# A change to a kernel

A Trainium2 kernel in raw Bass. Each change is traced through the code before it is run; then its result is given, and at the end why.

## The inputs

From the reference program:

~~~python
D_MODEL = 1024
BATCH = 1
SEQ = 256
DEPTH = 1
DEC_BATCH = 1
DEC_SEQ = 32
PAST_LEN = 512
CHUNK = 64
Q_BLOCK = 128
D_INNER = 2 * D_MODEL
SSM_HEAD_DIM = 64
SSM_HEADS = D_INNER // SSM_HEAD_DIM
SSM_GROUPS = 8
HEADS_PER_GROUP = SSM_HEADS // SSM_GROUPS
SSM_STATE = 128
CONV_WIDTH = 4
CONV_DIM = D_INNER + 2 * SSM_GROUPS * SSM_STATE
MLA_HEADS = 16
QK_NOPE = 128
QK_ROPE = 64
V_HEAD = 128
Q_RANK = 512
KV_RANK = 512
ROPE_THETA = 10000.0
ATTN_SCALE = (QK_NOPE + QK_ROPE) ** -0.5
D_FF = 4 * D_MODEL
RMS_EPS = 1e-6
LN_EPS = 1e-5
ALPHA = (2 * DEPTH) ** 0.25
BETA = (8 * DEPTH) ** -0.25
IN_SPLITS = [2 * D_MODEL,
             2 * D_MODEL + D_INNER,
             2 * D_MODEL + D_INNER + CONV_DIM,
             2 * D_MODEL + D_INNER + CONV_DIM + SSM_HEADS,
             2 * D_MODEL + D_INNER + CONV_DIM + SSM_HEADS + Q_RANK]
IN_COLS = 2 * D_MODEL + D_INNER + CONV_DIM + SSM_HEADS + Q_RANK + KV_RANK + QK_ROPE
~~~

The reference program's inputs, by name, type and shape:

~~~text
x_prompt: float32 [1, 256, 1024]
x_sample: float32 [1, 32, 1024]
cache_ckv: float32 [1, 1, 512, 512]
cache_kpe: float32 [1, 1, 512, 64]
state_ssm: float32 [1, 1, 32, 64, 128]
state_conv: float32 [1, 1, 3, 4096]
w_in: float32 [1, 1024, 9312]
b_gate: float32 [1, 2048]
conv_w: float32 [1, 4, 4096]
conv_b: float32 [1, 4096]
dt_bias: float32 [1, 32]
a_log: float32 [1, 32]
d_skip: float32 [1, 32]
ssm_norm_g: float32 [1, 2048]
w_ssm_proj: float32 [1, 2048, 1024]
q_norm_g: float32 [1, 512]
w_q_b: float32 [1, 512, 3072]
kv_norm_g: float32 [1, 512]
w_uk: float32 [1, 512, 16, 128]
w_uv: float32 [1, 512, 16, 128]
w_mla_proj: float32 [1, 2048, 1024]
w_out: float32 [1, 1024, 1024]
ln1_g: float32 [1, 1024]
ln1_b: float32 [1, 1024]
w_up: float32 [1, 1024, 4096]
w_down: float32 [1, 4096, 1024]
ln2_g: float32 [1, 1024]
ln2_b: float32 [1, 1024]
~~~

## The kernel

This version passes the check below. Parts that the changes do not touch are left out, as marked.

~~~python
from contextlib import ExitStack
import concourse.bass as bass
from concourse import mybir
F32 = mybir.dt.float32
F32R = mybir.dt.float32r
ALU = mybir.AluOpType
ACT = mybir.ActivationFunctionType
AX = mybir.AxisListType.X
P = 128
D_MODEL = 1024
SEQ, DEC_SEQ, PAST = 256, 32, 512
T = SEQ + DEC_SEQ
# ... lines 13 to 16 left out
HEADS, NOPE, ROPE, VDIM = 16, 128, 64, 128
HALF = ROPE // 2
RANK = 512
# ... lines 20 to 25 left out
RB = RANK // P
XB = D_INNER // P
CB = CONV_DIM // P
FB = D_FF // P
KEYS = PAST + DEC_SEQ
# ... lines 31 to 42 left out
ROUNDS = HEADS // 4
# ... lines 44 to 64 left out
C_ID, C_ONE, C_TRI, C_MASK, C_COS, C_SIN, C_ALL = 0, 128, 416, 544, 928, 1216, 1504
X_FIRST = 4
X_ROUND = (CB - X_FIRST) // ROUNDS
# ... lines 68 to 114 left out
def layer_program(nc, wst, xT, misc, vecs, consts, ukT, cacheT, cacheK, kpeT, stateS, stateC,
                  o_y, o_ckv, o_kpe, o_ssm, o_conv):
    ctx = ExitStack()
    with ctx:
        base = (nc.sbuf_base + 31) // 32 * 32
        end = [0]
        def at(name, shape, off, dt=F32):
            n = 4
            for s in shape[1:]:
                n *= s
            assert base + off + n <= nc.sbuf_usable_end, (name, off, n)
            end[0] = off + n
            return nc.alloc_sbuf_tensor_at(name, shape, dt, offset=base + off)
        def after(name, shape, dt=F32):
            return at(name, shape, (end[0] + 31) // 32 * 32, dt)
# ... lines 130 to 153 left out
        yn = at("yn", [P, CB, CW], Z_XC, F32R)
        Z_O = here()
        o = after("o", [P, HEADS, T])
        o_l = at("o_l", [P, HEADS, T], Z_O, F32R)
        Z_A = here()
        x0 = at("x0", [P, KB, T], Z_O)
        wmisc = after("wmisc", [P, KB, 96])
        q_h = at("q_h", [P, RB, T], Z_A, F32R)
# ... lines 162 to 165 left out
        ckvT = after("ckvT", [P, RB, KEYS])
        ckvK = after("ckvK", [P, 5, RANK])
        Z_B = here()
        dt_r = at("dt_r", [HEADS_SSM, T], Z_K)
# ... lines 170 to 178 left out
        assert end[0] <= Z_B
        qksq = at("qksq", [P, 2 * RB, T], Z_B)
# ... lines 181 to 184 left out
        qn4 = at("qn4", [P, 4, T], Z_B)
        qab = after("qab", [P, 2, T])
        qrot = after("qrot", [P, 2, T])
        kh = after("kh", [P, 4, SEQ])
        qz = after("qz", [P, 2, 4, DEC_SEQ])
        side = after("side", [P, 2, RANK])
# ... lines 191 to 201 stand in the diff
        o_h = at("o_h", [P, HEADS, T], Z_A, F32R)
        tz = after("tz", [P, KB, T])
        mixm = after("mixm", [P, KB, T])
        seg = after("seg", [P, 3, HPG, P])
# ... lines 206 to 221 left out
        mix_h = at("mix_h", [P, KB, T], Z_XH, F32R)
        mix_l = after("mix_l", [P, KB, T], F32R)
        h_h = at("h_h", [P, KB, T], Z_XH, F32R)
        h_l = after("h_l", [P, KB, T], F32R)
        ax = at("ax", [P, KB, T], Z_O)
        d1 = after("d1", [P, KB, T])
        d2 = at("d2", [P, KB, T], Z_O)
        ff_h = at("ff_h", [P, FB, T], Z_XC, F32R)
        assert end[0] <= Z_O
        ff_l = at("ff_l", [P, FB, T], Z_A, F32R)
# ... lines 232 to 243 left out
        ps_s = psum("ps_s", [P, 512])
        ps_ss = psum("ps_ss", [P, 512])
        ps_att = [ps_row[:, 0, :], ps_row[:, 1, :], ps_cb[:, :], ps_tr[:, :]]
        ident = con[:, C_ID:C_ID + P]
# ... lines 248 to 257 left out
        def sems(*names):
            return [sem(n) for n in names]
        x_in0, x_in1, misc_in, vec_in, con_in, cst_in = sems(
            "x_in0", "x_in1", "misc_in", "vec_in", "con_in", "cst_in")
        split_hi, split_lo, chunk_used, xh_done, xl_done = sems(
            "split_hi", "split_lo", "chunk_used", "xh_done", "xl_done")
        xp_state, xp_saved, xp_zero, tap3_done, tap_chain, conv_done, silu_done = sems(
            "xp_state", "xp_saved", "xp_zero", "tap3_done", "tap_chain", "conv_done", "silu_done")
        misc_done, dt_pre, m_dve, m_act, acum_ready, acum_split, dend_ready, m_pe, tok_ready = sems(
            "misc_done", "dt_pre", "m_dve", "m_act", "acum_ready", "acum_split", "dend_ready", "m_pe", "tok_ready")
        krot_done, kab_done, kpe_out, setup_done = sems("krot_done", "kab_done", "kpe_out", "setup_done")
        lat_sq, lat_sum, lat_std, lat_rec, lat_n, lat_hi, lat_lo = sems(
# ... lines 270 to 283 stand in the diff
            "tr_done", "tr_free", "xdt_done", "wx_done", "sdec_done", "y_done", "y_free", "yz_done")
        s_done, s_ready, sq_done, ss_done, var_in, std_done, rstd_done, bc_done = sems(
            "s_done", "s_ready", "sq_done", "ss_done", "var_in", "std_done", "rstd_done", "bc_done")
        norm_t, norm_h, norm_lo = sems("norm_t", "norm_h", "norm_lo")
        mix_g, mix_t, mix_hi, mix_lo, ax_in, ax_done = sems(
            "mix_g", "mix_t", "mix_hi", "mix_lo", "ax_in", "ax_done")
        ln_run, ln_sq, ln_pe, ln_d, ln_cm, ln_xb, ln_step, ln_std, ln_w, ln_z, h_hi, h_lo, ah_done = sems(
            "ln_run", "ln_sq", "ln_pe", "ln_d", "ln_cm", "ln_xb", "ln_step", "ln_std", "ln_w", "ln_z", "h_hi", "h_lo",
            "ah_done")
        ff_sq, ff_hi, ff_lo, y_ready, y_out = sems("ff_sq", "ff_hi", "ff_lo", "y_ready", "y_out")
# ... lines 294 to 297 left out
        side_in = [sem(f"side_in{i}") for i in range(2)]
        def wait_used(engine, name):
            engine.wait_ge(chunk_used, SEQ_OF[name] + 1)
        def wait_evac(engine, key):
            engine.wait_ge(acc_free[TURN_OF[key] % 2], TURN_OF[key] // 2 + 1)
# ... lines 303 to 306 left out
        att_last = ("x", fill(ROUNDS - 1, X_ROUND - 1))
        block = ctx.enter_context(nc.Block())
        @block.sync
        def _(sp):
            def load(s):
                if s >= RING:
                    sp.wait_ge(chunk_used, s - RING + 1)
# ... lines 314 to 332 left out
            sp.wait_ge(ckv_out, 16)
# ... lines 334 to 337 left out
        def _(pe):
            def passes(out, w, wl, mh, ml, first, last):
                pe.matmul(out, w, mh, start=first, stop=False)
                pe.matmul(out, w, ml, start=False, stop=False)
                return pe.matmul(out, wl, mh, start=False, stop=last)
# ... lines 343 to 346 left out
            def part(name, k, n=P):
                slot = SEQ_OF[name] % RING
                c = slice(k * n, (k + 1) * n)
                return whi[:, slot, c], wlo[:, slot, c]
# ... lines 351 to 354 left out
            def dense(name, out, rows=x_rows, k0=0, first=True, last=True):
                wait_split(name)
                for k in range(8):
                    mm = passes(out[:, 0:T], *part(name, k), *rows(k0 + k), first and k == 0, last and k == 7)
                return mm.then_inc(chunk_used, 1)
# ... lines 360 to 363 left out
            def lat_sums(j):
                pe.wait_ge(lat_sq, RB * j + RB)
                for k in range(RB):
                    mm = pe.matmul(ps_att[j][:, 0:T], ones, qksq[:, RB * j + k, :], start=k == 0, stop=k == RB - 1)
                mm.then_inc(lat_sum, 1)
# ... lines 369 to 371 left out
            for k in range(KB):
                mm = pe.matmul(ps_ss[0:96, 0:T], wmisc[:, k, :], x0[:, k, :], start=k == 0, stop=k == KB - 1)
            mm.then_inc(misc_done, 1)
# ... lines 375 to 387 left out
            for t, (c0, n) in enumerate(((0, P), (P, P), (SEQ, DEC_SEQ))):
                for j, src in enumerate((dt_v, acum, wend)):
                    pe.transpose(ps_tr[0:n, (3 * t + j) * 32:(3 * t + j + 1) * 32], src[:, c0:c0 + n],
                                 ident[0:32, 0:32])
# ... lines 392 to 394 left out
            for k in range(RB):
                mm = pe.transpose(ps_s[0:DEC_SEQ, k * P:(k + 1) * P], ckvn[:, k, SEQ:T], ident)
            mm.then_inc(ck_pe, 1)
            def q_part(i, c):
                wait_split(("qb", i, c))
                for j in range(2):
                    out = open_turn(("qb", i, c, j))
                    for k in range(RB):
                        mm = passes(out[:, 0:T], *part(("qb", i, c), RB * j + k), q_h[:, k, :], q_l[:, k, :],
                                    k == 0, k == RB - 1)
                    mm.then_inc(chunk_used if j else half_done, 1)
            def k_part(i, c):
                wait_split(("k", i, c))
                out = open_turn(("k", i, c))
                for j in range(2):
                    for k in range(RB):
                        mm = passes(out[:, j * SEQ:(j + 1) * SEQ], *part(("k", i, c), RB * j + k),
                                    ckv_h[:, k, 0:SEQ], ckv_l[:, k, 0:SEQ], k == 0, k == RB - 1)
                mm.then_inc(chunk_used, 1)
            def v_part(i, c):
                wait_split(("v", i, c))
                out = open_turn(("v", i, c))
                for t in range(2):
                    f = slice(t * P, (t + 1) * P)
                    for k in range(RB):
                        hi, lo = part(("v", i, c), k, 2 * P)
                        acc = out[:, t * 2 * P:(t + 1) * 2 * P]
                        pe.matmul(acc, ckv_h[:, k, f], hi, start=k == 0, stop=False)
# ... lines 423 to 434 stand in the diff
                if i:
                    pe.wait_ge(o_evac, 4 * i)
                else:
# ... lines 438 to 440 left out
                for h4 in range(4):
                    for q0, k1, c in blocks:
                        pe.matmul(ps_att[h4][:, c:c + k1], qn4[:, h4, q0:q0 + P], kh[:, h4, 0:k1],
# ... lines 444 to 456 stand in the diff
                pe.wait_ge(cache_in, 32)
                pe.wait_ge(kall_in, 64)
                pe.wait_ge(ckt_cp, 1)
                if i:
                    pe.wait_ge(os_evac, i)
                half = KEYS // 2
                for j, bank in enumerate((ps_s, ps_ss)):
                    keys = slice(j * half, (j + 1) * half)
                    for c in range(RB):
                        pe.matmul(bank[:, 0:half], qlat[:, c, :], ckvT[:, c, keys], start=c == 0, stop=False)
                    for c in range(2):
                        mm = pe.matmul(bank[:, 0:half], qz[:, c, :, :].rearrange("p h q -> p (h q)"),
                                       kall[:, c, keys], start=False, stop=c == 1)
                mm.then_inc(ssc_done, 1)
            def turn_probs(i):
                pe.wait_ge(p_norm, i + 1)
                for h4 in range(4):
                    for j in range(3):
                        mm = pe.transpose(ps_att[h4][:, j * P:(j + 1) * P], prob[:, h4, j * P:(j + 1) * P], ident)
                    mm.then_inc(at_done, 1)
            def turn_sample(i):
                pe.wait_ge(s_norm, i + 1)
                for j in range(5):
                    n = P if j < 4 else DEC_SEQ
                    mm = pe.transpose(ps_s[:, j * P:(j + 1) * P] if j < 4 else ps_ss[0:DEC_SEQ, 0:P],
                                      ssc[:, j * P:j * P + n], ident)
                mm.then_inc(st_done, 1)
            def o_latent(i):
                pe.wait_ge(st_cp, i + 1)
                pe.wait_ge(ck_cp, 1)
                for c in range(RB):
                    for j in range(5):
                        n = P if j < 4 else DEC_SEQ
                        mm = pe.matmul(ps_s[:, c * P:(c + 1) * P], ckvK[0:n, j, c * P:(c + 1) * P], ssT[0:n, j, :],
# ... lines 491 to 504 stand in the diff
                for h4 in range(4):
                    pe.wait_ge(at_cp, 4 * i + h4 + 1)
                    out = ps_att[h4]
                    pe.matmul(out[:, 0:SEQ], vh[:, 0, h4, :], prob[:, h4, 0:SEQ], start=True, stop=False)
                    pe.matmul(out[:, P:SEQ], vh[:, 1, h4, :], prob[:, h4, SEQ:384], start=False,
                              stop=True).then_inc(o_done, 1)
            for i in range(ROUNDS):
                def conv(j):
                    dense(("x", fill(i, j)), open_turn(("x", fill(i, j))))
                pe.wait_ge(lat_lo, 1)
                q_part(i, 2)
                q_part(i, 0)
                q_part(i, 1)
# ... lines 518 to 531 stand in the diff
                conv(2)
                conv(3)
                turn_probs(i)
                turn_sample(i)
                conv(4)
                o_latent(i)
                v_part(i, 0)
# ... lines 539 to 544 stand in the diff
                if g:
                    pe.wait_ge(y_free, g)
                for h4 in range(HPG):
                    out = ps_row[:, h4 // 2, (h4 % 2) * SEQ:(h4 % 2 + 1) * SEQ]
                    head = pick[:, HPG * g + h4:HPG * g + h4 + 1].to_broadcast([2 * HEADS_SSM, P])
                    pe.matmul(out, head, acum_s[:, 0:SEQ], start=True, stop=True)
# ... lines 551 to 555 left out
            def tokens(g, t):
# ... lines 557 to 562 left out
                for j, b in enumerate((2 * g, 2 * g + 1, XB + g)):
                    mm = pe.transpose(ps_tr[0:n, j * P:(j + 1) * P], xc[:, b, c0:c0 + n], ident)
                mm.then_inc(tr_done, 1)
            def cb_products(g):
# ... lines 567 to 569 left out
                pe.matmul(ps_cb[:, 0:SEQ], bm[:, 0:P], cm[:, 0:SEQ], start=True, stop=True)
                pe.matmul(ps_cb[:, SEQ:384], bm[:, P:SEQ], cm[:, P:SEQ], start=True, stop=True)
                pe.matmul(ps_cb[0:DEC_SEQ, 384:384 + DEC_SEQ], bm[:, SC:CW], cm[:, SC:CW],
                          start=True, stop=True).then_inc(cb_done, 1)
            def outputs(g):
# ... lines 575 to 579 left out
                for pair in range(2):
                    def target(e):
                        return ps_row[64 * e:64 * e + 64, pair, :]
                    def feed(e):
                        h4 = 2 * pair + e
                        return h4, slice(64 * h4, 64 * h4 + 64)
# ... lines 586 to 595 left out
                    for e in range(2):
                        h4, hc = feed(e)
                        mm = pe.matmul(target(e)[:, SEQ:T], xdt[0:DEC_SEQ, 2, hc], segs[:, h4, :],
                                       start=False, stop=True)
                mm.then_inc(y_done, 1)
# ... lines 601 to 612 left out
            def square_sums(g):
# ... lines 614 to 617 left out
                pe.matmul(ps_ss[:, 0:T], ones, sqs[:, 1, :], start=False, stop=True).then_inc(ss_done, 1)
            def o_rows(k):
                return o_h[:, k, :], o_l[:, k, :]
            pe.wait_ge(o_evac, HEADS)
            pe.wait_ge(os_evac, ROUNDS)
            pe.wait_ge(acum_split, 2)
            decay_rows(0)
            for g in range(GROUPS):
# ... lines 626 to 640 left out
                if g:
                    pe.wait_ge(o_lo, ROUNDS)
# ... lines 643 to 681 left out
            def first_sum(n):
                pe.wait_ge(ln_run, (3 + 2 + 6) * n + 3)
                pe.matmul(ps_s[:, 0:T], ones, lnt[:, 1, :], start=True, stop=True).then_inc(ln_pe, 1)
            def last_sums(n, d):
# ... lines 686 to 689 left out
                pe.matmul(ps_s[:, 0:T], ones, d[:, 7, :], start=False, stop=True).then_inc(ln_pe, 1)
                pe.wait_ge(ln_sq, 8 * n + 8)
                pe.matmul(ps_ss[:, 0:T], ones, sq[:, 7, :], start=False, stop=True).then_inc(ln_pe, 1)
# ... lines 693 to 703 left out
            for k in range(KB):
                pe.wait_ge(h_lo, k + 1)
                for b in range(2):
                    mm = passes(out[b][:, 0:T], *part(("u", b), k), h_h[:, k, :], h_l[:, k, :], k == 0, k == 7)
                    if k == 7:
                        mm.then_inc(chunk_used, 1)
# ... lines 710 to 723 left out
        def _(act):
            def hi(s):
                if s < CHUNKS:
                    act.wait_ge(raw_loaded[s % RING], 16 * (s // RING + 1))
                    if s >= RING:
                        act.wait_ge(chunk_used, s - RING + 1)
                    act.copy(whi[:, s % RING, :], wraw[:, s % RING, :]).then_inc(split_hi, 1)
            def ahead(name):
                hi(SEQ_OF[name] + LEAD)
            def x_high(j):
                c = slice(4 * j, 4 * j + 4)
                act.copy(xh[:, c, :], x0[:, c, :]).then_inc(xh_done, 1)
# ... lines 736 to 742 left out
            def latent(name, j):
                wait_used(act, name)
                act.activation(qksq[:, j, :], acc_of(name)[:, 0:T], ACT.Square).then_inc(lat_sq, 1)
                act.copy(qk[:, j, :], acc_of(name)[:, 0:T]).then_inc(acc_sem(name), 1)
# ... lines 747 to 751 left out
            def lat_high(j):
                act.wait_ge(lat_n, j + 1)
                act.copy((ckv_h if j else q_h)[:], (ckvn if j else qn)[:]).then_inc(lat_hi, 1)
# ... lines 755 to 772 left out
            def conv_in(b):
# ... lines 774 to 781 left out
                act.copy(xp[:, u, 4:260], acc_of(name)[:, 0:SEQ]).then_inc(acc_sem(name), 1)
# ... lines 783 to 805 left out
            act.dma_start(o_ckv, ckvn[:]).then_inc(ckv_out, 16)
# ... lines 807 to 811 left out
            def q_copy(i, c, tile, b):
                for j in range(2):
                    key = ("qb", i, c, j)
                    if j:
                        wait_used(act, ("qb", i, c))
                    else:
                        act.wait_ge(half_done, 3 * i + {2: 0, 0: 1, 1: 2}[c] + 1)
                    act.copy(tile[:, b + j, :], acc_of(key)[:, 0:T]).then_inc(acc_sem(key), 1)
            def k_copy(i, c):
                wait_used(act, ("k", i, c))
                act.copy(kh[:, 2 * c:2 * c + 2, :].rearrange("p h k -> p (h k)"),
                         acc_of(("k", i, c))).then_inc(acc_sem(("k", i, c)), 1)
            def v_copy(i, c):
                act.wait_ge(v_ready, 2 * i + c + 1)
                act.copy(vh[:, :, 2 * c:2 * c + 2, :].rearrange("p t h v -> p t (h v)"),
# ... lines 827 to 835 left out
            def sample_exp(i):
                act.wait_ge(samax, i + 1)
                act.activation(ssc[:], ssc[:], ACT.Exp, bias=stat[:, 1, 8:9],
                               accum_out=stat[:, 2, 8:9]).then_inc(saexp, 1)
            def prob_copy(i):
                for h4 in range(4):
                    act.wait_ge(at_done, 4 * i + h4 + 1)
                    act.copy(prob[:, h4, :], ps_att[h4][:, 0:384]).then_inc(at_cp, 1)
            def o_copy(i):
                for h4 in range(4):
                    act.wait_ge(o_done, 4 * i + h4 + 1)
# ... lines 847 to 852 stand in the diff
                def fill_in(j):
                    ahead(("x", fill(i, j)))
# ... lines 855 to 862 stand in the diff
                for c in range(2):
                    ahead(("k", i, c))
                    k_copy(i, c)
                fill_in(0)
# ... lines 867 to 874 left out
                prob_copy(i)
                conv_in(fill(i, 3))
                conv_out_block(fill(i, 2))
                fill_in(4)
# ... lines 879 to 892 stand in the diff
            def decays(g):
                act.wait_ge(seg_done, g + 1)
                act.activation(seg[:], seg[:], ACT.Exp)
                act.activation(segs[:], segs[:], ACT.Exp).then_inc(exp_done, 1)
# ... lines 897 to 915 left out
            def variance(g):
                act.wait_ge(ss_done, g + 1)
                f = slice(32 * (g % 4), 32 * (g % 4) + 32)
                act.copy(rstd[f, g // 4, :], ps_ss[f, 0:T]).then_inc(var_in, 1)
# ... lines 920 to 923 left out
            def norm_high(j):
                act.wait_ge(norm_t, j + 1)
                act.copy(yn[:, 2 * j:2 * j + 2, 0:T], yt[:]).then_inc(norm_h, 1)
            def o_high(r):
                f = slice(4 * r, 4 * r + 4)
                act.wait_ge(o_evac, 4 * r + 4)
                act.wait_ge(os_evac, r + 1)
                act.copy(o_h[:, f, :], o[:, f, :]).then_inc(o_hi, 1)
# ... lines 932 to 1014 left out
            def ff_high(b):
                act.wait_ge(ff_sq, b + 1)
                act.copy(ff_h[:, b, :], ff[:, b % 2, :]).then_inc(ff_hi, 1)
# ... lines 1018 to 1044 left out
        def _(dve):
            stt = dve.scalar_tensor_tensor
            tt = dve.tensor_tensor
            def lo(s):
                if s < CHUNKS:
                    dve.wait_ge(split_hi, s + 1)
                    tt(wlo[:, s % RING, :], wraw[:, s % RING, :], whi[:, s % RING, :].bitcast(F32),
                       ALU.subtract).then_inc(split_lo, 1)
            def ahead(name):
                lo(SEQ_OF[name] + LEAD)
            def x_low(j):
                c = slice(4 * j, 4 * j + 4)
                dve.wait_ge(xh_done, j + 1)
                tt(xl[:, c, :], x0[:, c, :], xh[:, c, :].bitcast(F32), ALU.subtract).then_inc(xl_done, 1)
# ... lines 1059 to 1079 left out
            def lat_low(j):
                dve.wait_ge(lat_hi, j + 1)
                full, high, low = (ckvn, ckv_h, ckv_l) if j else (qn, q_h, q_l)
                tt(low[:], full[:], high[:].bitcast(F32), ALU.subtract).then_inc(lat_lo, 1)
# ... lines 1084 to 1105 left out
            tt(krot[:, 0, :], kt[:, 2, :], kt[:, 3, :], ALU.subtract).then_inc(krot_done, 1)
# ... lines 1107 to 1110 left out
            tt(krot[:, 1, :], kt[:, 2, :], kt[:, 3, :], ALU.add).then_inc(krot_done, 1)
# ... lines 1112 to 1115 left out
            dve.tensor_reduce(hmask[:], ident.rearrange("p (h i) -> p h i", h=4), AX, ALU.add).then_inc(setup_done, 1)
# ... lines 1117 to 1122 left out
            dve.tensor_tensor_scan(acum[:, 0:SEQ], one_row[:, 0:SEQ], dta[:, 0:SEQ], 0.0, ALU.mult,
                                   ALU.add).then_inc(acum_ready, 1)
            dve.tensor_tensor_scan(acum[:, SEQ:T], one_row[:, SEQ:T], dta[:, SEQ:T], 0.0, ALU.mult,
# ... lines 1126 to 1132 left out
            tt(acum_s[HEADS_SSM:2 * HEADS_SSM, :], acum[:], acum_s[0:HEADS_SSM, :].bitcast(F32), ALU.subtract
# ... lines 1134 to 1138 left out
            dve.tensor_scalar(dend[:], ident[0:32, 0:32], small[:, 1:2], None, ALU.mult).then_inc(dend_ready, 1)
# ... lines 1140 to 1148 left out
            def rotate(i):
                wait_evac(dve, ("qb", i, 2, 0))
                wait_evac(dve, ("qb", i, 2, 1))
                if i:
                    dve.wait_ge(o_done, 4 * i)
                    dve.wait_ge(qz_ready, i)
                else:
                    dve.wait_ge(lat_lo, 2)
                tt(rope_t[:, 0:2, :], qab[:], cos.unsqueeze(1).to_broadcast([P, 2, T]), ALU.mult)
                tt(rope_t[:, 2:4, :], qab[:], sin.unsqueeze(1).to_broadcast([P, 2, T]), ALU.mult).then_inc(rope_m, 1)
# ... lines 1159 to 1167 stand in the diff
                    dve.wait_ge(sc_done, 4 * i + h4 + 1)
                    y = stt(prob[:, h4, :], ps_att[h4][:, 0:384], SCALE, mask, ALU.mult, ALU.add)
                y.then_inc(sc_evac, 1)
                dve.wait_ge(sc_evac, i + 1)
# ... lines 1172 to 1175 left out
            def sample_max(i):
                half = KEYS // 2
                dve.wait_ge(ssc_done, i + 1)
                dve.tensor_scalar(ssc[:, 0:half], ps_s[:, 0:half], SCALE, None, ALU.mult)
                dve.tensor_scalar(ssc[:, half:KEYS], ps_ss[:, 0:half], SCALE, None, ALU.mult).then_inc(stat_step, 1)
                dve.wait_ge(stat_step, 5 * i + 2)
                dve.tensor_reduce(stat[:, 0, 8:9], ssc[:], AX, ALU.max).then_inc(stat_step, 1)
# ... lines 1183 to 1193 left out
            def sample_scale(i):
                dve.wait_ge(saexp, i + 1)
                dve.reciprocal(stat[:, 3, 8:9], stat[:, 2, 8:9]).then_inc(stat_step, 1)
                dve.wait_ge(stat_step, 5 * i + 5)
                dve.tensor_scalar(ssc[:], ssc[:], stat[:, 3, 8:9], None, ALU.mult).then_inc(s_norm, 1)
            def sample_copy(i):
# ... lines 1200 to 1209 stand in the diff
                if i == 0:
                    dve.wait_ge(ck_pe, 1)
                    dve.tensor_copy(ckvK[0:DEC_SEQ, 4, :], ps_s[0:DEC_SEQ, :]).then_inc(ck_cp, 1)
                ahead(("qb", i, 0))
                rotate(i)
# ... lines 1215 to 1238 stand in the diff
                ahead(("x", fill(i, 6)))
            def heads(g, rows, t, kind, free):
                return tokv[0:rows, t, kind, HPG * g:HPG * g + 4].unsqueeze(2).to_broadcast([rows, HPG, free])
            def decay_log(g):
                dve.wait_ge(rows_done, g + 1)
                for t in range(2):
                    for h4 in range(HPG):
                        c = (h4 % 2) * SEQ + t * P
                        stt(seg[:, 2 * t, h4, :], ps_row[:, h4 // 2, c:c + P],
                            tokv[:, t, 1, HPG * g + h4:HPG * g + h4 + 1], tri, ALU.subtract, ALU.min)
                tt(seg[:, 1, :, :].rearrange("p (r h) i -> p r h i", r=2),
                   ps_row[:].rearrange("p r (h i) -> p r h i", h=2)[:, :, :, P:SEQ],
                   tokv[:, 0, 1, HPG * g:HPG * g + 4].rearrange("p (r h) -> p r h", r=2).unsqueeze(3)
                   .to_broadcast([P, 2, 2, P]), ALU.subtract)
                dve.wait_ge(erow_done, g + 1)
                tt(segs[:], ps_tr[0:DEC_SEQ, 384:512].rearrange("p (h i) -> p h i", h=HPG),
                   heads(g, DEC_SEQ, 2, 1, DEC_SEQ), ALU.subtract).then_inc(seg_sub, 1)
                dve.wait_ge(seg_sub, g + 1)
                tt(segs[:], segs[:], tri[0:DEC_SEQ, 0:DEC_SEQ].unsqueeze(1).to_broadcast([DEC_SEQ, HPG, DEC_SEQ]),
                   ALU.min).then_inc(seg_done, 1)
            def tokens(g, t):
                n = P if t < 2 else DEC_SEQ
                dve.wait_ge(tr_done, 3 * g + t + 1)
                tt(xdt[0:n, t, :].rearrange("p (h d) -> p h d", h=HPG),
# ... lines 1263 to 1265 left out
            def ending(g, t):
                n = P if t < 2 else DEC_SEQ
                dve.wait_ge(xdt_done, 3 * g + t + 1)
                tt(wx[0:n, t, :].rearrange("p (h d) -> p h d", h=HPG),
                   xdt[0:n, t, :].rearrange("p (h d) -> p h d", h=HPG),
                   heads(g, n, t, 2, 64), ALU.mult).then_inc(wx_done, 1)
            def products(g):
                dve.wait_ge(exp_done, g + 1)
                dve.wait_ge(cb_done, g + 1)
                tt(seg[:], seg[:], ps_cb[:, 0:384].rearrange("p (a i) -> p a i", a=3).unsqueeze(2)
                   .to_broadcast([P, 3, HPG, P]), ALU.mult)
                tt(segs[:], segs[:], ps_cb[0:DEC_SEQ, 384:384 + DEC_SEQ].unsqueeze(1)
                   .to_broadcast([DEC_SEQ, HPG, DEC_SEQ]), ALU.mult).then_inc(m_done, 1)
                tt(c_dec[:], e_row[:], xc[:, XB + GROUPS + g, SC:CW].unsqueeze(1).to_broadcast([P, HPG, DEC_SEQ]),
# ... lines 1280 to 1286 left out
            def gated(g):
# ... lines 1288 to 1297 left out
                tt(xc[:, 2 * g:2 * g + 2, 0:T], ysb[:], zt[:], ALU.mult).then_inc(yz_done, 1)
            def end_state(g):
# ... lines 1300 to 1304 left out
                tt(s_out[:, g % 2, 1, :], s_dec[:], ps_s[:, 2 * P:4 * P], ALU.add).then_inc(s_ready, 1)
# ... lines 1306 to 1316 left out
            def norm_low(j):
                dve.wait_ge(norm_h, j + 1)
                tt(yn[:, yn_slot(2 * j):yn_slot(2 * j) + 2, 0:T], yt[:], yn[:, 2 * j:2 * j + 2, 0:T].bitcast(F32),
                   ALU.subtract).then_inc(norm_lo, 1)
            def o_low(r):
                f = slice(4 * r, 4 * r + 4)
                dve.wait_ge(o_hi, r + 1)
                tt(o_l[:, f, :], o[:, f, :], o_h[:, f, :].bitcast(F32), ALU.subtract).then_inc(o_lo, 1)
# ... lines 1325 to 1387 left out
            def mixed(b):
# ... lines 1389 to 1400 left out
                tt(mixt[:, b % 2, :], mixt[:, b % 2, :], mixm[:, b, :], ALU.add).then_inc(mix_t, 1)
            def mix_low(b):
                dve.wait_ge(mix_hi, b + 1)
                stt(mix_l[:, b, :], mixt[:, b % 2, :], 0.5, mix_h[:, b, :].bitcast(F32), ALU.mult,
                    ALU.subtract).then_inc(mix_lo, 1)
# ... lines 1406 to 1422 left out
            def block_sum(n, src, d, b):
                key = out_key(n, b)
                if b >= 4:
                    dve.wait_ge(ln_cm, n + 1)
                    tt(lxb[:, b % 2, :], src[:, b, :], lnt[:, 0, :], ALU.subtract).then_inc(ln_xb, 1)
# ... lines 1428 to 1431 left out
            def centre(n, d):
                dve.wait_ge(ln_pe, 3 * n + 1)
                dve.tensor_scalar(lnt[:, 0, :], ps_s[:, 0:T], 1.0 / 512, None, ALU.mult).then_inc(ln_cm, 1)
# ... lines 1435 to 1438 left out
            def moments(n, d):
                dve.wait_ge(ln_pe, 3 * n + 2)
                dve.tensor_scalar(lnt[:, 4, :], ps_s[:, 0:T], 1.0 / D_MODEL, None, ALU.mult).then_inc(ln_step, 1)
# ... lines 1442 to 1445 left out
                stt(lnt[:, 5, :], ps_ss[:, 0:T], 1.0 / D_MODEL, lnt[:, 6, :], ALU.mult, ALU.add).then_inc(ln_step, 1)
# ... lines 1447 to 1456 left out
            def h_low(b):
                dve.wait_ge(h_hi, b + 1)
                stt(h_l[:, b, :], d1[:, b, :], v1(V_LN1B + b), h_h[:, b, :].bitcast(F32), ALU.add,
                    ALU.subtract).then_inc(h_lo, 1)
# ... lines 1461 to 1476 left out
            def ff_low(b):
                dve.wait_ge(ff_hi, b + 1)
                tt(ff_l[:, b, :], ff[:, b % 2, :], ff_h[:, b, :].bitcast(F32), ALU.subtract).then_inc(ff_lo, 1)
            for b in range(FB):
# ... lines 1481 to 1485 left out
                tt(ff[:, b % 2, :], rl[:, b % 2, :], rl[:, b % 2, :], ALU.mult).then_inc(ff_sq, 1)
# ... lines 1487 to 1503 left out
        def _(pool):
# ... lines 1505 to 1522 left out
            for q in range(4):
                f = slice(32 * q, 32 * q + 32)
                if q:
                    pool.wait_ge(kab_done, 2 * q)
                pool.tensor_copy(kall[f, :, PAST:KEYS], krot[:, :, SEQ:T]).then_inc(kab_done, 1)
                pool.wait_ge(kab_done, 2 * q + 1)
                pool.tensor_copy(kab[f, :, :], krot[:, :, 0:SEQ]).then_inc(kab_done, 1)
# ... lines 1530 to 1532 left out
            def sample_rows(g):
                if g:
                    pool.wait_ge(rows_done, g)
                pool.tensor_tensor(rows_s[:], acum_s[:, SEQ:T].bitcast(F32).unsqueeze(1).to_broadcast(
# ... lines 1537 to 1539 left out
            pool.wait_ge(setup_done, 1)
            sample_rows(0)
            pool.wait_ge(lat_n, 2)
            pool.wait_ge(tok_ready, 1)
# ... lines 1544 to 1557 stand in the diff
                if i:
                    pool.wait_ge(ssc_done, i)
# ... lines 1560 to 1572 stand in the diff
                if g >= 2:
                    pool.wait_ge(y_done, g - 1)
                    pool.wait_ge(sdec_done, g - 1)
                pool.dma_start(s_in[:, g % 2, :], stateS[g]).then_inc(state_in[g % 2], 16)
# ... lines 1577 to 1592 left out
            def norm_runs(n, d, keys):
# ... lines 1594 to 1624 left out
                for b in range(2, KB):
                    pool.tensor_tensor(d[:, b, :], d[:, b, :], lnt[:, 4, :], ALU.subtract).then_inc(ln_w, 1)
# ... lines 1627 to 1645 left out
def _layout(x, np):
# ... lines 1647 to 1650 left out
    def blocks(w):
# ... lines 1652 to 1668 left out
    qb = f["w_q_b"].reshape(RANK, HEADS, NOPE + ROPE)
# ... lines 1670 to 1697 left out
    return dict(
        wst=wst, xT=xT.reshape(KB, P, T).transpose(1, 0, 2), misc=misc, vecs=vecs, consts=_constants(np),
        ukT=uk.transpose(1, 2, 0), cacheT=cache.T.reshape(RB, P, PAST).transpose(1, 0, 2),
# ... lines 1701 to 1728 left out
~~~

## The check

Each version is built for the chip and then run in the instruction-level simulator with its race detector on. The run must end, and the outputs must be finite and agree with the reference within bounds. A version can fail by a data race, a semaphore race, a deadlock, NaN or inf, wrong values, a read of memory that it has not written, or a refusal by the build. The simulator fills memory that was never written with NaN and refuses most reads of bytes that still belong to an earlier tile.

## Change 1, to the kernel above

~~~diff
--- before.py
+++ after.py
@@ -191,11 +191,11 @@
         prob = after("prob", [P, 4, 384])
         rope_t = at("rope_t", [P, 4, T], end[0] - 4 * 384 * 4)
         vh = at("vh", [P, 2, 4, VDIM], end[0] - 4 * T * 4 + 4 * 384 * 4)
+        side_v = at("side_v", [P, 2, RANK], end[0] - 2 * RANK * 4)
         qlat = after("qlat", [P, RB, P])
-        olat_l = at("olat_l", [P, RB, P], end[0] - RB * P * 4, F32R)
+        olat = at("olat", [P, RB, P], end[0] - RB * P * 4)
         ssc = after("ssc", [P, KEYS])
-        olat_h = at("olat_h", [P, RB, P], end[0] - KEYS * 4, F32R)
-        ssT = at("ssT", [P, 5, P], end[0] - RB * P * 4 + KEYS * 4)
+        ssT = after("ssT", [P, 5, P])
         stat = after("stat", [P, 4, 12])
         xp = after("xp", [P, 2, XW])
         cv = after("cv", [P, 2, CW])
@@ -270,14 +270,14 @@
             "lat_sq", "lat_sum", "lat_std", "lat_rec", "lat_n", "lat_hi", "lat_lo")
         ckv_out, conv_out, ck_pe, ck_cp, ckt_cp, cache_in, kall_in = sems(
             "ckv_out", "conv_out", "ck_pe", "ck_cp", "ckt_cp", "cache_in", "kall_in")
-        half_done, rope_m, rope_done, qz_ready, qlat_done, qlat_cp = sems(
-            "half_done", "rope_m", "rope_done", "qz_ready", "qlat_done", "qlat_cp")
+        half_done, rope_m, rope_done, qz_ready, qnat_done, qnat_cp, qlat_done, qlat_cp = sems(
+            "half_done", "rope_m", "rope_done", "qz_ready", "qnat_done", "qnat_cp", "qlat_done", "qlat_cp")
         sc_done, sc_evac, stat_step, amax, samax, aexp, saexp, p_norm, s_norm = sems(
             "sc_done", "sc_evac", "stat_step", "amax", "samax", "aexp", "saexp", "p_norm", "s_norm")
-        at_done, at_cp, ssc_done, st_done, st_cp, ol_done, ol_hi, ol_lo = sems(
-            "at_done", "at_cp", "ssc_done", "st_done", "st_cp", "ol_done", "ol_hi", "ol_lo")
-        v_ready, o_done, o_evac, os_evac, o_hi, o_lo = sems(
-            "v_ready", "o_done", "o_evac", "os_evac", "o_hi", "o_lo")
+        at_done, at_cp, ssc_done, st_done, st_cp, ol_done, ol_cp = sems(
+            "at_done", "at_cp", "ssc_done", "st_done", "st_cp", "ol_done", "ol_cp")
+        v_ready, o_done, o_evac, os_nat, os_done, os_evac, o_hi, o_lo = sems(
+            "v_ready", "o_done", "o_evac", "os_nat", "os_done", "os_evac", "o_hi", "o_lo")
         rows_made, rows_done, seg_sub, seg_done, erow_done, exp_done, cb_done, m_done, c_done = sems(
             "rows_made", "rows_done", "seg_sub", "seg_done", "erow_done", "exp_done", "cb_done", "m_done", "c_done")
         tr_done, tr_free, xdt_done, wx_done, sdec_done, y_done, y_free, yz_done = sems(
@@ -423,12 +423,21 @@
                         pe.matmul(acc, ckv_h[:, k, f], lo, start=False, stop=False)
                         mm = pe.matmul(acc, ckv_l[:, k, f], hi, start=False, stop=k == RB - 1)
                 mm.then_inc(v_ready, 1)
-            def q_latent(i, h4):
-                wait_evac(pe, ("qb", i, h4 // 2, h4 % 2))
-                pe.wait_ge(side_in[h4 % 2], 16 * (2 * i + h4 // 2 + 1))
+            def q_latent(i):
+                for j in range(2):
+                    pe.wait_ge(side_in[j], 32 * (i + 1))
+                    for c in range(2):
+                        wait_evac(pe, ("qb", i, j, c))
+                for h4 in range(4):
+                    rows = (side_v if h4 // 2 else side)[:, h4 % 2, :]
+                    mm = pe.matmul(ps_s[32 * h4:32 * h4 + 32, :], qn4[:, h4, SEQ:T], rows, start=True, stop=True)
+                mm.then_inc(qnat_done, 1)
+            def turn_q_latent(i):
+                pe.wait_ge(qnat_cp, i + 1)
+                if i:
+                    pe.wait_ge(os_evac, i)
                 for c in range(RB):
-                    mm = pe.matmul(ps_s[:, c * P + 32 * h4:c * P + 32 * h4 + 32], side[:, h4 % 2, c * P:(c + 1) * P],
-                                   qn4[:, h4, SEQ:T], start=True, stop=True)
+                    mm = pe.transpose(ps_ss[:, c * P:(c + 1) * P], ssc[:, c * P:(c + 1) * P], ident)
                 mm.then_inc(qlat_done, 1)
             blocks = ((0, P, 0), (P, SEQ, P))
             def scores(i):
@@ -444,13 +453,14 @@
                                   start=q0 == 0, stop=False)
                 pe.wait_ge(rope_done, i + 1)
                 pe.wait_ge(kab_done, 8)
-                for h4 in range(4):
-                    f = slice(32 * h4, 32 * h4 + 32)
-                    for q0, k1, c in blocks:
-                        for half in range(2):
+                for q0, k1, c in blocks:
+                    for half in range(2):
+                        for h4 in range(4):
+                            f = slice(32 * h4, 32 * h4 + 32)
                             mm = pe.matmul(ps_att[h4][:, c:c + k1], qrot[f, half, q0:q0 + P], kab[f, half, 0:k1],
                                            start=False, stop=q0 > 0 and half == 1)
-                    mm.then_inc(sc_done, 1)
+                            if q0 and half:
+                                mm.then_inc(sc_done, 1)
             def sample_scores(i):
                 pe.wait_ge(qlat_cp, i + 1)
                 pe.wait_ge(qz_ready, i + 1)
@@ -491,14 +501,19 @@
                                        start=j == 0, stop=j == 4)
                 mm.then_inc(ol_done, 1)
             def sample_out(i):
-                pe.wait_ge(ol_lo, i + 1)
-                for h4 in range(4):
-                    q = slice(32 * h4, 32 * h4 + 32)
-                    for k in range(RB):
-                        mm = passes(ps_ss[:, q], *part(("v", i, h4 // 2), 2 * k + h4 % 2), olat_h[:, k, q],
-                                    olat_l[:, k, q], k == 0, k == RB - 1)
-                    if h4 % 2:
-                        mm.then_inc(chunk_used, 1)
+                pe.wait_ge(ol_cp, i + 1)
+                for k in range(RB):
+                    for low in range(2):
+                        for h4 in range(4):
+                            q = slice(32 * h4, 32 * h4 + 32)
+                            weights = part(("v", i, h4 // 2), 2 * k + h4 % 2)[low]
+                            mm = pe.matmul(ps_ss[q, 0:VDIM], olat[:, k, q], weights.bitcast(F32),
+                                           start=k + low == 0, stop=k == RB - 1 and low == 1)
+                            if k == RB - 1 and low and h4 % 2:
+                                mm.then_inc(chunk_used, 1)
+            def turn_sample_out(i):
+                pe.wait_ge(os_nat, i + 1)
+                pe.transpose(ps_ss[:, 0:P], ssT[:, 0, :], ident).then_inc(os_done, 1)
             def prompt_out(i):
                 wait_evac(pe, ("v", i, 0))
                 wait_evac(pe, ("v", i, 1))
@@ -518,14 +533,10 @@
                 pe.wait_ge(lat_lo, 2)
                 k_part(i, 0)
                 pe.wait_ge(ck_cp, 1)
-                if i:
-                    pe.wait_ge(ol_lo, i)
-                q_latent(i, 0)
-                q_latent(i, 1)
                 k_part(i, 1)
+                q_latent(i)
                 conv(0)
-                q_latent(i, 2)
-                q_latent(i, 3)
+                turn_q_latent(i)
                 scores(i)
                 conv(1)
                 sample_scores(i)
@@ -539,6 +550,7 @@
                 v_part(i, 1)
                 sample_out(i)
                 conv(5)
+                turn_sample_out(i)
                 prompt_out(i)
                 conv(6)
             def decay_rows(g):
@@ -847,6 +859,9 @@
                     act.copy(o[:, 4 * i + h4, 0:SEQ], ps_att[h4][:, 0:SEQ]).then_inc(o_evac, 1)
             def o_sample_copy(i):
                 wait_used(act, ("v", i, 1))
+                act.copy(ssT[:, 0, :], ps_ss[:, 0:VDIM]).then_inc(os_nat, 1)
+            def o_sample_turned(i):
+                act.wait_ge(os_done, i + 1)
                 act.copy(o[:, 4 * i:4 * i + 4, SEQ:T],
                          ps_ss[:, 0:P].rearrange("p (h q) -> p h q", h=4)).then_inc(os_evac, 1)
             for i in range(ROUNDS):
@@ -855,8 +870,8 @@
                     conv_in(fill(i, j))
                 ahead(("qb", i, 2))
                 q_copy(i, 2, qab, 0)
+                ahead(("qb", i, 0))
                 conv_out_block(fill(i, 0) - 1)
-                ahead(("qb", i, 0))
                 q_copy(i, 0, qn4, 0)
                 ahead(("qb", i, 1))
                 q_copy(i, 1, qn4, 2)
@@ -879,14 +894,15 @@
                 conv_out_block(fill(i, 3))
                 ahead(("v", i, 0))
                 act.wait_ge(ol_done, i + 1)
-                act.copy(olat_h[:].rearrange("p c q -> p (c q)"), ps_s[:]).then_inc(ol_hi, 1)
+                act.copy(olat[:].rearrange("p c q -> p (c q)"), ps_s[:]).then_inc(ol_cp, 1)
                 v_copy(i, 0)
                 ahead(("v", i, 1))
                 v_copy(i, 1)
                 conv_out_block(fill(i, 4))
+                o_sample_copy(i)
                 ahead(("x", fill(i, 5)))
-                o_sample_copy(i)
                 conv_in(fill(i, 5))
+                o_sample_turned(i)
                 o_copy(i)
                 fill_in(6)
                 conv_out_block(fill(i, 5))
@@ -1159,9 +1175,12 @@
                 dve.wait_ge(rope_m, i + 1)
                 tt(qrot[:, 0, :], rope_t[:, 0, :], rope_t[:, 3, :], ALU.subtract)
                 tt(qrot[:, 1, :], rope_t[:, 1, :], rope_t[:, 2, :], ALU.add).then_inc(rope_done, 1)
+            def qnat_copy(i):
+                dve.wait_ge(qnat_done, i + 1)
+                dve.tensor_copy(ssc[:, 0:RANK], ps_s[:]).then_inc(qnat_cp, 1)
             def qlat_copy(i):
-                dve.wait_ge(qlat_done, 4 * i + 4)
-                dve.tensor_copy(qlat[:].rearrange("p c q -> p (c q)"), ps_s[:]).then_inc(qlat_cp, 1)
+                dve.wait_ge(qlat_done, i + 1)
+                dve.tensor_copy(qlat[:].rearrange("p c q -> p (c q)"), ps_ss[:]).then_inc(qlat_cp, 1)
             def prob_max(i):
                 dve.wait_ge(ckv_out, 16)
                 for h4 in range(4):
@@ -1200,10 +1219,6 @@
                 dve.wait_ge(st_done, i + 1)
                 dve.tensor_copy(ssT[:, 0:4, :].rearrange("p c q -> p (c q)"), ps_s[:])
                 dve.tensor_copy(ssT[0:DEC_SEQ, 4, :], ps_ss[0:DEC_SEQ, 0:P]).then_inc(st_cp, 1)
-            def o_latent_low(i):
-                dve.wait_ge(ol_hi, i + 1)
-                tt(olat_l[:].rearrange("p c q -> p (c q)"), ps_s[:],
-                   olat_h[:].rearrange("p c q -> p (c q)").bitcast(F32), ALU.subtract).then_inc(ol_lo, 1)
             for i in range(ROUNDS):
                 ahead(("qb", i, 2))
                 conv(fill(i, 0) - 1)
@@ -1215,24 +1230,24 @@
                 ahead(("qb", i, 1))
                 ahead(("k", i, 0))
                 ahead(("k", i, 1))
+                qnat_copy(i)
                 ahead(("x", fill(i, 0)))
+                qlat_copy(i)
                 conv(fill(i, 0))
-                qlat_copy(i)
                 ahead(("x", fill(i, 1)))
                 prob_max(i)
                 conv(fill(i, 1))
                 ahead(("x", fill(i, 2)))
                 sample_max(i)
                 prob_scale(i)
+                sample_scale(i)
                 conv(fill(i, 2))
-                sample_scale(i)
                 ahead(("x", fill(i, 3)))
+                sample_copy(i)
                 conv(fill(i, 3))
-                sample_copy(i)
                 ahead(("x", fill(i, 4)))
                 conv(fill(i, 4))
                 ahead(("v", i, 0))
-                o_latent_low(i)
                 ahead(("v", i, 1))
                 ahead(("x", fill(i, 5)))
                 conv(fill(i, 5))
@@ -1544,14 +1559,24 @@
             pool.wait_ge(kpe_out, 16)
             pool.tensor_copy(ckvT[:, :, PAST:KEYS], ckvn[:, :, SEQ:T]).then_inc(ckt_cp, 1)
             pool.wait_ge(lat_lo, 1)
-            def side_load(i, h4):
-                if 4 * i + h4 >= 2:
-                    pool.wait_ge(qlat_done, 4 * i + h4 - 1)
-                pool.dma_start(side[:, h4 % 2, :], ukT[4 * i + h4]).then_inc(side_in[h4 % 2], 16)
-            side_load(0, 0)
-            side_load(0, 1)
+            def side_load(i):
+                if i:
+                    pool.wait_ge(qnat_done, i)
+                for h4 in range(2):
+                    pool.dma_start(side[:, h4, :], ukT[4 * i + h4]).then_inc(side_in[0], 16)
+            def side_v_load(i):
+                if i:
+                    pool.wait_ge(o_done, 4 * i)
+                else:
+                    pool.wait_ge(lat_lo, 2)
+                    pool.wait_ge(ck_pe, 1)
+                    pool.wait_ge(ckv_out, 16)
+                for h4 in range(2):
+                    pool.dma_start(side_v[:, h4, :], ukT[4 * i + 2 + h4]).then_inc(side_in[1], 16)
+            side_load(0)
             pool.dma_start(ckvT[:, :, 0:PAST], cacheT).then_inc(cache_in, 16)
             pool.dma_start(ckvK[:, 0:4, :], cacheK).then_inc(cache_in, 16)
+            side_v_load(0)
             for i in range(ROUNDS):
                 pool.wait_ge(rope_done, i + 1)
                 pool.wait_ge(setup_done, 1)
@@ -1560,13 +1585,12 @@
                 pool.tensor_tensor(qz[:], qrot[:, :, SEQ:T].unsqueeze(2).to_broadcast([P, 2, 4, DEC_SEQ]),
                                    hmask[:].unsqueeze(1).unsqueeze(3).to_broadcast([P, 2, 4, DEC_SEQ]), ALU.mult
                                    ).then_inc(qz_ready, 1)
-                side_load(i, 2)
-                side_load(i, 3)
                 for j in range(X_ROUND):
+                    if j == X_ROUND - 1 and i + 1 < ROUNDS:
+                        side_v_load(i + 1)
                     conv(fill(i, j))
                     if j == 1 and i + 1 < ROUNDS:
-                        side_load(i + 1, 0)
-                        side_load(i + 1, 1)
+                        side_load(i + 1)
             pool.wait_ge(xp_saved, CB)
             pool.dma_start(o_conv, cnew[:]).then_inc(conv_out, 16)
             def state_load(g):
~~~

### Trace

1. The diff, hunk by hunk.
 - Layout: `side_v` added; `olat_h`/`olat_l` (F32R) become one F32 `olat`; `ssT` placed by `after`.
 - Semaphores: `qnat_done`, `qnat_cp`, `ol_cp`, `os_nat`, `os_done` added; `ol_hi`, `ol_lo` removed.
 - PE `q_latent`: one matmul per head into a quadrant of `ps_s`; `turn_q_latent` transposes `ssc` into `ps_ss`.
 - PE `scores`: rope loops reordered over `ps_att`.
 - PE `sample_out`: F32, output in quadrants of `ps_ss`; `turn_sample_out` added.
 - PE round order, with the `ol_lo` wait dropped.
 - ACT: `o_sample_copy` writes `ssT`, `o_sample_turned` writes `o`; two reorderings.
 - DVE: `qnat_copy` added, `qlat_copy` reads `ps_ss`, `o_latent_low` removed, sample steps moved earlier.
 - Pool: `side_load` per pair, `side_v_load` into `side_v`.

2. Bytes. Let E be the end of `prob` (6144 bytes). `rope_t` starts at E-6144 and ends at E-1536. `vh` starts at E-1536-4608+6144 = E and ends at E+4096. `side_v` starts at E+4096-4096 = E, exactly on `vh`. `qlat` takes E+4096 to E+6144 and `olat` sits on it. `ssc` takes 2176 bytes, a multiple of 32, so `ssT` lands where it was. No growth.

3. `q_latent` operands. `qn4[:, h4, SEQ:T]` is [128,32] stationary and `rows` is [128,512] moving, both F32. The output is [32,512], one 2 KiB bank, on partitions 0, 32, 64, 96. The Trainium skill's PSUM page makes the start flag clear bits per bank and quadrant, so four `start=True` matmuls do not disturb each other. Column tiles may share a bank. Legal.

4. Values. `ssc[32*h4+q, r]` is the sum over nope of q times `ukT`. Transposing block c gives rank rows by (h4,q) columns, the old layout of `qlat`. The two halves use `side` for heads 0,1 and `side_v` for 2,3, loaded from `ukT[4*i+h4]` and `ukT[4*i+2+h4]`. They match `(side_v if h4 // 2 else side)[:, h4 % 2, :]`.

5. Counts on the side loads. `side_in[0]` gets 2×16 per round and is awaited at 32(i+1): 32, 64, and 128 in round 3. Only full sums are awaited, and the next pair is issued after `qnat_done` i+1, past PE's wait. `side_in[1]` likewise, behind `o_done` 4(i+1). No partial count can satisfy a wait.

6. Is `side_v` overwritten or does it overwrite `vh` early? `side_v_load(i+1)` waits for `o_done` 4(i+1), so `prompt_out(i)` has read `vh`. `v_copy(i+1)` waits for `v_ready`, incremented by PE after `q_latent(i+1)`. Both directions are held.

7. Is the first `side_v` load safe over setup buffers? Lines 181 to 184 are left out. If `ckvn` lies there, its readers are the output DMA (`ckv_out` 16), the PE transposes (`ck_pe` 1), ACT and DVE splitting (`lat_lo` 2), and Pool's own copy with `ckt_cp`. The first three are awaited. The last is an earlier instruction on Pool, without a wait on `ckt_cp` before the DMA. The DMA is SWDGE: a pair of the Q7 cores that run the copy generates its descriptors, and three other waits in `side_v_load` stand between. The Trainium skill does not state completion order for this pair, and the overlap itself is unseen, so some risk stays here.

8. `ps_s` cycle. In round i, `q_latent` writes it after `sample_out(i-1)`, which waited for `ol_cp`. Round 0 is covered by `ck_cp`. `qnat_copy` reads it; `sample_scores` waits for `qlat_cp`, later on DVE.

9. `ps_ss` cycle. `turn_q_latent(i)` waits for `os_evac` i, and in round 0 for `qnat_cp` 1. The readers of the misc sums in `ps_ss` stand in left-out setup lines. A DVE reader precedes `qnat_copy` in DVE's strict FIFO; an ACT reader precedes the `q_copy` whose evacuation PE awaits. Then `sample_scores` waits for `qlat_cp`, and `sample_out` follows `st_cp` in `o_latent`. `turn_sample_out` waits for `os_nat`, attached to the ACT read. Each reuse has its reader's semaphore.

10. `ssc` and `ssT`. `qnat_copy(i)` follows `sample_copy(i-1)` on DVE, which waited for `st_done`, so the transposes have read `ssc`. `sample_max` rewrites it after `ssc_done`, behind `turn_q_latent` on PE. ACT writes `ssT[:, 0, :]` after `wait_used(("v", i, 1))`, hence after `o_latent`. The next DVE write needs `st_done` i+2, behind the `ssT` transpose in PE's ordered matmuls.

11. `olat` over `qlat`. ACT writes after `ol_done`, past `sample_scores`. DVE rewrites `qlat` after `qlat_done` i+2, past `sample_out(i)`. Held without `ol_lo`.

12. `sample_out` arithmetic. `part(("v", i, h4 // 2), 2 * k + h4 % 2)` is the 128-column block that `v_part` reads as head h4%2 of k. Output is q rows by v columns, hi plus lo, both `bitcast(F32)`. `start` holds only at k=0, low=0, once per quadrant. `chunk_used` rises at h4=1 and h4=3 of the last pass: two increments, in chunk order, each after that chunk's last read. The transpose gives v rows by (h,q), as `o` expects.

13. `scores`. Head h4 keeps row tile 32*h4 and its own bank, `ps_row` 0 and 1, `ps_cb`, `ps_tr`. Concurrent row tiles therefore hit different banks, which the PSUM collision warning requires. `sc_done` rises four times, in h4 order, each on that head's last matmul.

14. Can the round stall? DVE: `qnat_copy` needs `k_part(i,1)`, split earlier. `qlat_copy` needs PE `conv(0)`, whose chunk was split LEAD chunks before (value unseen), and whose bank ACT frees in `k_copy(i,0)`. `sample_scale` before `conv(fill(i, 2))` needs ACT's exp; lines 867 to 874 are left out, but the printed `conv_out_block(fill(i, 2))` comes after `prob_copy`, which needs no DVE block 2. `sample_copy` before `conv(fill(i, 3))` needs PE `conv(3)`, `turn_probs`, `turn_sample`; none needs DVE block 3.

15. ACT and Pool. ACT copies `ps_ss`, does `conv_in(fill(i, 5))`, then awaits `os_done`; PE runs `conv(5)` then `turn_sample_out`. Same order. Pool holds block 6 until `o_done` 4(i+1); `prompt_out(i)` needs blocks only up to 5, and PE's `conv(6)` follows it. In round 3 no load is issued. The cycle never closes.

16. Tail and statistics. `stat_step` order is unchanged, since `sample_scale` still follows `prob_scale`. Pool's later loads follow the last block 6, which ACT feeds after `o_sample_turned` and `o_copy`, so late `ssT` use is over.

17. Weighing. No printed line gives a fault. The riskiest access is the first `side_v` DMA over setup data, closed by `lat_lo` 2, `ck_pe` and `ckv_out`, with Pool's own copy resting on queue order. Next is the `ps_ss` reuse in round 0, closed by `qnat_cp`. The forecast is that the check should pass, with a data race as the leading alternative.

Verdict before the run: it passes the check (chance of passing: 77 in 100).

### Result

The version failed with a data race.

~~~text
RaceCondition: Single-core race (core 0)
WRITE(side_v_104) without proper synchronization with prior op READ(ckvn_93) which is Pool instruction #27, but this WRITE is only synchronized with Pool instructions through #21. The current op is SDMA packets on SWDGE queue 0 (qPoolDynamic) engines 0,1,2,3,4,5,6,7,8,9,10,11,12,13,14,15 (#8 on engine 0).
Prior Instruction I-10571 :  PL TensorCopy wait:S[kpe_out]>=16 out=[dt.float32@ckvT_78_set+512:[[2176, 128], [544, 4], [1, 32]]] in=[dt.float32@ckvn_93_set+256:[[1152, 128], [288, 4], [1, 32]]]  update:S[ckt_cp]++1
Current Instruction I-10580 :  PL DMACopy wait:S[ckv_out]>=16 out=[dt.float32@side_v_104_set:[[1024, 128], [1, 512]]] in=[dt.float32@in_ukT_set+131072:[[512, 128], [1, 512]]] queue=qPoolDynamic mode=Copy oob_is_err=True cce_op=AluOpType.bypass single_packet=False ant_dge_precooked=False  update:S[side_in1]+=16
~~~

## Trying a fix

Step 7 named this pair: Pool instruction #27, the `ckvn` copy raising `ckt_cp`, against the `side_v` DMA, synchronized with Pool only through #21. Queue order does not complete the read. The round 0 branch of `side_v_load` must wait for `ckt_cp` 1; later rounds need no such wait.

~~~diff
--- before.py
+++ after.py
@@ -1571,4 +1571,5 @@
                     pool.wait_ge(lat_lo, 2)
                     pool.wait_ge(ck_pe, 1)
+                    pool.wait_ge(ckt_cp, 1)
                     pool.wait_ge(ckv_out, 16)
                 for h4 in range(2):
~~~

`ckt_cp` rises on completion of the copy itself, so both DMAs of the first `side_v` pair are ordered after its read of `ckvn`. The copy stands earlier on Pool and depends on nothing behind the new wait, so no cycle arises and no space changes. The remaining risk is another setup buffer under `side_v` or `ssc`, in left-out lines, or a later fault that the race hid. A pass is the likelier outcome. Chance of passing: 82 in 100.

The patched version passed the check.

The pass confirms that the missing wait was the fault and that no further one shows in the check; the patched version was not run on a chip. The patch cures the pair. It adds one wait, in the round 0 branch of `side_v_load`. No other printed place shows the same slip. The reordered loops and copies ran only as part of the whole.

## Why change 1 failed

The deciding rule is on the Trainium skill's GPSIMD page: completion of a Pool instruction releases whatever waits on its semaphore, and does not hold back the next Pool instruction. Before the change, the bytes at E were first rewritten by ACT's `v_copy`, behind `v_ready`. PE raises that after `sample_scores`, where it waits for `ckt_cp` 1.

For the detector nothing orders the unpatched pair. The copy is short, and four waits and four earlier DMA issues stand between; whether the unpatched pair goes wrong on a chip is unclear and not run.

The trace in hindsight. Step 7 found the exact pair and let it go. It leaned on the Q7 cores that generate the descriptors and on three waits that concern other readers. Step 17 wrote that the copy was "resting on queue order" and still counted the access as closed.

What was assumed is that issue order on Pool implies completion. Step 7's claim that no completion order is stated for this pair is no ground for that, since the GPSIMD page makes consecutive Pool instructions no barrier between cores.

The printed code showed the gap: `ckt_cp` is incremented by the copy, and the one printed wait on it is PE's `pe.wait_ge(ckt_cp, 1)` in `sample_scores`, which orders nothing on Pool before the first `side_v` DMA. The three waits written into `side_v_load` for round 0 are events around `ckvn`, which made the overlap likely. Step 17's "No printed line gives a fault" passed over this gap. The placement of `ckvn` stands in left-out lines, so the overlap itself is shown only by the message.

The byte sums in step 2 and the counts in step 5 recount correctly.

To carry over. When a new DMA is placed over an old buffer, list every reader and writer of that buffer, the issuing engine's own instructions included. Require that each is complete before the DMA is issued, by a wait or an explicit drain on the issuing engine, or through a chain of semaphore waits that reaches the issuing engine.
